# A change to a kernel

A Trainium2 kernel in raw Bass. Each change is traced through the code before it is run; then its result is given, and at the end why.

## The inputs

From the reference program:

~~~python
D_MODEL = 1024
BATCH = 1
SEQ = 512
DEPTH = 1
ROPE_THETA = 500000.0
NORM_EPS = 1e-6
BLOCK_Q = 128
MLA_HEADS = 8
MLA_NOPE_DIM = 64
MLA_ROPE_DIM = 32
MLA_QK_DIM = MLA_NOPE_DIM + MLA_ROPE_DIM
MLA_V_DIM = 64
MLA_Q_RANK = 384
MLA_KV_RANK = 256
MLA_WIDTH = MLA_HEADS * MLA_V_DIM
DIFF_HEADS = 4
DIFF_HEAD_DIM = 64
DIFF_V_DIM = 2 * DIFF_HEAD_DIM
DIFF_ROT_DIM = DIFF_HEAD_DIM // 4
DIFF_QK_WIDTH = DIFF_HEADS * 2 * DIFF_HEAD_DIM
DIFF_WIDTH = DIFF_HEADS * DIFF_V_DIM
N_BRANCHES = 2
IN_SIZES = (MLA_Q_RANK, MLA_KV_RANK, MLA_ROPE_DIM, DIFF_QK_WIDTH, DIFF_QK_WIDTH, DIFF_WIDTH, N_BRANCHES * D_MODEL)
IN_WIDTH = MLA_Q_RANK + MLA_KV_RANK + MLA_ROPE_DIM + 2 * DIFF_QK_WIDTH + DIFF_WIDTH + N_BRANCHES * D_MODEL
FFN_HIDDEN = ((-(-8 * D_MODEL // 3) + 255) // 256) * 256
CHUNK = 64
EPS = 1e-6
ATT_HEADS = 16
ATT_KV_HEADS = 2
HEAD_DIM = 64
ATT_GROUP = ATT_HEADS // ATT_KV_HEADS
ATT_WIDTH = ATT_HEADS * HEAD_DIM
KV_WIDTH = ATT_KV_HEADS * HEAD_DIM
def setup_inputs(seed=0):
    out = dict(first_inputs(seed))
    for name, value in second_inputs(seed + 1).items():
        if name != "x":
            out[name + "_2"] = value
    return out
def setup_inputs(seed=0):
    import zlib
    import numpy as np
    out = dict(_drawn_inputs(seed))
    spreads = {}
    factors = {'norm_mix_g': 3.063,
     'b_gate': 3.195,
     'mla_q_norm_g': 8.0,
     'mla_kv_norm_g': 8.0,
     'diff_lambda_k1': 8.0,
     'diff_lambda_q2': 8.0,
     'diff_subln_g': 6.647,
     'norm_ffn_g': 3.972,
     'norm_final_g': 2.842,
     'norm_g_2': 3.021,
     'b_merge_2': 24.562,
     'att_sinks_2': 64.0,
     'sg_b_2': 2.905,
     'sg_ln_g_2': 8.0,
     'sg_ln_b_2': 29.666}
    for name, (base, spread) in spreads.items():
        noise = np.random.default_rng([zlib.crc32(name.encode()), seed]).standard_normal(out[name].shape)
        drawn = base * np.exp(spread * noise) if base else spread * noise
        out[name] = __import__('jax').numpy.asarray(drawn.astype(out[name].dtype))
    for name, factor in factors.items():
        out[name] = (out[name] * factor).astype(out[name].dtype)
    return out
~~~

## The kernel

This version passes the check below. Parts that the changes do not touch are left out, as marked.

~~~python
import math
from contextlib import ExitStack
import concourse.bass as bass
from concourse import mybir
ALU = mybir.AluOpType
ACT = mybir.ActivationFunctionType
AX = mybir.AxisListType
F32 = mybir.dt.float32
F32R = mybir.dt.float32r
I32 = mybir.dt.int32
P = 128
S = 512
TT = S // P
D = 1024
KD = D // P
# ... lines 16 to 35 left out
COUNTS = [("lat", 4), ("dv", 2), ("qn", 2), ("qp", 1), ("kn", 2), ("mv", 1), ("dk", 2), ("dq", 2),
# ... lines 37 to 39 left out
          ("sgo", 4), ("wo", 7)]
# ... lines 41 to 55 left out
SUM_SLOT = {"out": {"P6": 0, "P7": 1, "P4": 0}, "prod0": {"P6": 0, "P5": 1, "P7": 2, "P4": 0}, "wo": {"P6": 0, "P7": 1, "P4": 0}}
SUM_SLOT["prod1"] = SUM_SLOT["prod0"]
SUM_LOADS = {"out": 0, "prod0": 6, "prod1": 14, "wo": 22}
SUM_WHOLE = {"out": {"P7": 4, "P6": 5, "P4": 6}, "prod0": {"P7": 6, "P5": 6, "P6": 7, "P4": 8}, "wo": {"P7": 4, "P6": 5, "P4": 6}}
SUM_WHOLE["prod1"] = SUM_WHOLE["prod0"]
GROUPED = ("out", "prod0", "prod1", "wo")
ORDER = {n: ("P1", "P2", "P6", "P7", "P5", "P4", "P3") if n == "out" else PRODUCTS for n in GROUPED}
PRODUCT = {U0[n] + i: (n, p) for n in GROUPED for i, p in enumerate(ORDER[n])}
SUMMED_AT = {n: 4 * i for i, n in enumerate(GROUPED)}
SUM_HI_AT = {"out": 0, "prod0": 4, "prod1": 16, "wo": 28}
# ... lines 66 to 76 left out
AT_AT = H_AT + KF - PLAIN0
SG_AT = AT_AT + KD
Y_AT = SG_AT + KD
# ... lines 80 to 137 left out
def mla_tiles(p):
    h, ts = p // 3, MLA_TILES[p % 3]
    at = [P * sum(t + 1 for t in ts[:i]) for i in range(len(ts))]
    return [(4 * h + t, t, slice(a, a + P * (t + 1))) for t, a in zip(ts, at)]
# ... lines 142 to 159 left out
def build(nc, A):
    with ExitStack() as ctx:
# ... lines 162 to 185 left out
        tmp = keep("tmp", [P, 2, S])
# ... lines 187 to 213 left out
        with ExitStack() as b2:
# ... lines 215 to 223 left out
            gu = b2keep("gu", [P, KD, S])
# ... lines 225 to 256 left out
        def row_scratch(i):
            return (tmp if i < 3 else last_sum)[:, :, :]
# ... lines 259 to 317 left out
        merged, chunk_hi_made, chunk_lo_made, silu_made, h_made = sems(
            "merged chunk_hi_made chunk_lo_made silu_made h_made")
        x_gained, down_squared, x3_made = sems("x_gained down_squared x3_made")
        (sum_landed, half_made, p1_kept, product_kept, s_summed, op_hi_made, op_made) = sems(
            "sum_landed half_made p1_kept product_kept s_summed op_hi_made op_made")
# ... lines 323 to 331 left out
        t1_landed, sm_summed = sems("t1_landed sm_summed")
        (y_sum, fin_squared, pre_made, fin_rooted, fin_made, fin_made_act) = sems(
            "y_sum fin_squared pre_made fin_rooted fin_made fin_made_act")
# ... lines 335 to 345 left out
        def quarter(n, half, side):
            m, k0 = {"out": (wout, 0), "wo": (wo2, 0)}.get(n) or (w_down, 8 * int(n[-1]))
            return m[:, k0 + half:k0 + 8:2, 512 * side:512 * side + 512]
        def raw_sum(u):
            n, p = PRODUCT[u]
            if p == "P5" and n in ("out", "wo"):
                return stage[:, u % 2, :] if n == "out" else t1_y[:, :]
            return {"out": osum, "wo": tsum}.get(n, sums)[:, SUM_SLOT[n][p], :]
# ... lines 354 to 411 left out
        def _(sp):
# ... lines 413 to 487 left out
            for u in range(U0["q2"], U0["wo"]):
# ... lines 489 to 502 left out
            u = U0["wo"]
# ... lines 504 to 525 left out
        def _(pool):
# ... lines 527 to 530 left out
            pool.memset(tmp[:, 0, 0:P], 0.0).then_inc(pool_chain, 1)
            pool.memset(tmp[:, 1, :], 0.0).then_inc(pool_chain, 1)
            pool.memset(halfpi, math.pi / 2).then_inc(pool_chain, 1)
            pool.wait_ge(pool_chain, 4)
            pool.affine_select(out=tmp[:, 0, 0:P], in_=tmp[:, 0, 0:P], compare_op=ALU.is_ge, fill=NEG, base=0,
                               pattern=[[-1, P]], channel_multiplier=1).then_inc(consts_made, 1)
            wv = tmp[:, 1, :].rearrange("p (e n) -> p e n", e=2)
# ... lines 538 to 543 left out
            G = nc.gpsimd
            linked = [4]
            def linked_after(ins):
                linked[0] += 1
                ins.then_inc(pool_chain, 1)
                pool.wait_ge(pool_chain, linked[0])
            pool.wait_ge(sincos_made, 2)
            pool.wait_ge(xr_spread, 1)
            pool.wait_ge(lat_scaled, 2 * TT)
            for i in range(2):
                linked_after(G.tensor_tensor(rope_d[:, i, :], rope_d[:, i, :], xr_b[:, :], ALU.mult))
            for n in range(2 * DH):
                dst = dk[:, n, :] if n < DH else dq[:, n % 2, :]
                t = tmp[:, n % 2, :]
                pool.wait_ge(d_swapped, n + 1)
                linked_after(G.tensor_tensor(dst, dst, rope_d[:, 0, :], ALU.mult))
                linked_after(G.tensor_tensor(t, t, rope_d[:, 1, :], ALU.mult))
                G.tensor_tensor(dst, dst, t, ALU.add).then_inc(d_roped, 1)
            v, y, t = diff_var, diff_rstd, diff_nt
            for hd in range(DH):
                pool.wait_ge(o_squared, TT * (hd + 1))
                linked_after(G.tensor_scalar(v, diff_ssq, 1.0 / DV, EPS, ALU.mult, ALU.add))
                if hd:
                    pool.wait_ge(o_scaled, TT * hd)
                linked_after(G.tensor_scalar(y.bitcast(I32), v.bitcast(I32), -0.5, float(0x5f3759df),
                                             ALU.mult, ALU.add))
                for step in range(3):
                    linked_after(G.tensor_tensor(t, y, y, ALU.mult))
                    linked_after(G.tensor_tensor(t, t, v, ALU.mult))
                    linked_after(G.tensor_scalar(t, t, -0.5, 1.5, ALU.mult, ALU.add))
                    if step < 2:
                        linked_after(G.tensor_tensor(y, y, t, ALU.mult))
                    else:
                        G.tensor_tensor(y, y, t, ALU.mult).then_inc(diff_rstd_made, 1)
                        pool.wait_ge(diff_rstd_made, hd + 1)
            def block_into(out, signal, n, half, side, add=False):
                out = out.rearrange("p (k n) -> p k n", k=4)
                (pool.dma_start(out, quarter(n, half, side), accum_op=ALU.add) if add else
                 pool.dma_start(out, quarter(n, half, side))).then_inc(signal, 16)
            u = U0["out"]
            pool.wait_ge(diff_pv_done, 4 * DH)
            for i in range(2):
                block_into(osum[:, i, :], sum_landed, "out", 0, 1)
            pool.wait_ge(sum_landed, 16 * 2)
            for i in range(2):
                block_into(osum[:, i, :], sum_landed, "out", 1, 1, add=True)
            pool.wait_ge(sum_landed, 16 * 4)
            block_into(osum[:, 0, :], sum_landed, "out", 0, 0, add=True)
            pool.wait_ge(w_landed[u % 2], landed_count(u + 4))
            block_into(stage[:, u % 2, :], t1_landed, "out", 0, 1, add=True)
            pool.wait_ge(w_lo_made, unit_of("out", "P6") + 1)
            pool.wait_ge(sum_landed, 16 * 5)
            block_into(osum[:, 0, :], sum_landed, "out", 1, 0, add=True)
            for g in range(GROUPS):
                n = f"prod{g}"
                pool.wait_ge(w_lo_made, ffn_unit(1) + 1 if g == 0 else unit_of("prod0", "P4") + 1)
                block_into(sums[:, 2, :], sum_landed, n, 0, 1)
                block_into(sums[:, 0, :], sum_landed, n, 0, 1)
                block_into(sums[:, 1, :], sum_landed, n, 0, 0)
                pool.wait_ge(sum_landed, 16 * (SUM_LOADS[n] + 3))
                block_into(sums[:, 2, :], sum_landed, n, 1, 1, add=True)
                block_into(sums[:, 0, :], sum_landed, n, 1, 1, add=True)
                block_into(sums[:, 1, :], sum_landed, n, 0, 1, add=True)
                pool.wait_ge(sum_landed, 16 * (SUM_LOADS[n] + 6))
                block_into(sums[:, 0, :], sum_landed, n, 0, 0, add=True)
                pool.wait_ge(w_lo_made, unit_of(n, "P6") + 1)
                pool.wait_ge(sum_landed, 16 * (SUM_LOADS[n] + 7))
                block_into(sums[:, 0, :], sum_landed, n, 1, 0, add=True)
            pool.wait_ge(consts_landed, 80)
            for p in range(WIN_STEPS + 2):
                if p < WIN_PIECES:
                    h, c = window_head(p % 8, 0), 2 * (p % 4)
                    j = 16 * (p // 8 % 2) + h
                    pool.wait_ge(win_max_made, p + 1)
                    G.tensor_tensor(dsink[:, c:c + 2], sinkb[:, h:h + 3:2], nm2[:, j:j + 3:2], ALU.add
                                    ).then_inc(sink_diff, 1)
                if 1 <= p <= WIN_PIECES:
                    q = p - 1
                    j0, c = 0 if q // 8 else P, 2 * (q % 4)
                    pool.wait_ge(rden_made, q + 1)
                    G.tensor_scalar(prob2[:, q % 4, 256 + j0:512], prob2[:, q % 4, 256 + j0:512], rden2[:, c + 1:c + 2],
                                    None, ALU.mult).then_inc(win_p_ready, 1)
                for u, m in WIN_STREAM.banks.get(p - 1, ()):
                    n = 2 * (u - U0["zs"]) + m
# ... lines 628 to 633 stand in the diff
                block_into(tsum[:, i, :], sum_landed, n, 0, 1)
# ... lines 635 to 646 stand in the diff
        @block.scalar
        def _(act):
            act.dma_start(rows[0:ROWS[0][1], :], row_source(ROWS[0][0])).then_inc(first_row_landed, 16)
            act.wait_ge(ident_made, 1)
            nc.scalar.activation(fin_root[:, 5:6], ident[:, 0:1], ACT.Copy)
            def hi(u):
                s = u % 2
                src, k, w = unit_source(u)
                raw = stage[:, s, 0:k * w]
                if u in PRODUCT and src is None:
                    n, p = PRODUCT[u]
                    raw = raw_sum(u)
                    if p == "P5" and n in ("out", "wo"):
                        act.wait_ge(t1_landed, 16 if n == "out" else 48)
                    else:
                        act.wait_ge(sum_landed, 16 * (SUM_LOADS[n] + SUM_WHOLE[n][p]))
                else:
                    act.wait_ge(w_landed[s], landed_count(u))
                if u >= 2:
                    act.wait_ge(w_used, u - 1)
                nc.scalar.activation(w_hi[:, s, 0:k * w], raw, ACT.Copy).then_inc(w_hi_made, 1)
            def bank(u, b):
                g, m = group_of(u) + b // 2, b % 2
                by, count = FULL[g, m]
                if by == "first":
                    act.wait_ge(first_bank_full, count)
                else:
                    act.wait_ge(w_used, count)
                return ps_mm[:, 2 * pair_of(g) + m, :]
            def hi_half(u, h):
                s = u % 2
                src, k, w = unit_source(u)
                act.wait_ge(w_landed[s], landed_count(u))
                if u >= 2:
                    act.wait_ge(w_used, u - 1)
                n = k * w // 2
                ins = nc.scalar.activation(w_hi[:, s, h * n:(h + 1) * n], stage[:, s, h * n:(h + 1) * n], ACT.Copy)
                if h:
                    ins.then_inc(w_hi_made, 1)
            def squares(src, out, acc, signal):
                nc.scalar.activation(out, src, ACT.Square, accum_out=acc).then_inc(signal, 1)
            def norm_hi_chunk(row, base, k):
                act.wait_ge(norm_turned, base + k + 1)
                nc.scalar.activation(act_hi[:, k, :], side_bank(k), ACT.Copy, scale=gain(row, k)).then_inc(norm_hi, 1)
            def norm_hi_chunks(row, base):
                for k in range(KD):
                    norm_hi_chunk(row, base, k)
            def gate_bank(u, m, c):
                g = (gates, gates_b)[c // 8][:, c % 8, :]
                act.wait_ge(bank_free, freed(u, m))
                nc.scalar.activation(g, g, ACT.Tanh, scale=0.5,
                                     bias=hcol[:, ROW0["b_gate"] + c:ROW0["b_gate"] + c + 1]).then_inc(gates_made, 1)
            def diff_bank(u, m):
                n = 2 * (u - U0["dk"]) + m
                if n < DH:
                    nc.scalar.activation(dk[:, n, :], bank(u, m), ACT.Copy).then_inc(bank_free_act, 1)
                else:
                    if n >= DH + 2:
                        act.wait_ge(qd_lo_made, 2 * (n - DH - 1))
                    nc.scalar.activation(dq[:, n % 2, :], bank(u, m), ACT.Copy, scale=DD ** -0.5
                                         ).then_inc(bank_free_act, 1)
            def diff_q_hi(hd):
                act.wait_ge(d_roped, DH + hd + 1)
                for e in range(2):
                    rr = slice(e * DD, e * DD + DD)
                    nc.scalar.activation(qd[rr, 2 * hd + e, :], dq[rr, hd % 2, :], ACT.Copy).then_inc(qd_hi_made, 1)
            def diff_k_hi(hd):
                act.wait_ge(d_roped, hd + 1)
                act.wait_ge(s_full, 6 * hd + 6)
                nc.scalar.activation(kd_hi[:, 2 * hd, :], dk[:, hd, :], ACT.Copy).then_inc(kd_hi_made, 1)
            def part_squares(i, t, kind, src, out, signal):
                c = 8 * kind + 4 * i + t
                squares(src[:, t, 512 * i:512 * i + 512], out, part[:, c:c + 1], signal)
            def first_pair(m, signal):
                nc.scalar.activation(act_hi[:, 0, 2 * m * P:2 * (m + 1) * P].rearrange("p (t n) -> p t n", t=2),
                                     ps_mm[:, 2 * m:2 * m + 2, 0:P], ACT.Copy, scale=col[:, 0:1]).then_inc(signal, 1)
            def first_chunk(k):
                cc = slice(QR * k, QR * k + QR)
                act.wait_ge(first_landed[k], 16)
                nc.scalar.activation(w_hi[:, 0, cc], stage[:, 0, cc], ACT.Copy
# ... lines 727 to 741 left out
            for t in range(TT):
# ... lines 743 to 746 left out
                squares(x_in[:, t, :], tmp[:, :, :].rearrange("p a n -> p (a n)"), ssq[:, 12 + t:13 + t], norm_squared)
# ... lines 748 to 755 left out
            def latent_squares(n, t, a, b):
# ... lines 757 to 759 left out
                squares(lat[:, t, a:b], tmp[:, 0, 0:b - a], ssq[:, 4 * (n // 4) + t:4 * (n // 4) + t + 1], lat_squared)
# ... lines 761 to 798 left out
            for p in range(MLA_STEPS + 3):
                if p > LAG and (p - LAG - 1) % 3 == 2 and p - LAG - 1 < NP:
                    h = (p - LAG - 1) // 3
                    rr = slice((h % 2) * MV, (h % 2) * MV + MV)
# ... lines 803 to 919 left out
            def ffn_squares(n, t):
# ... lines 921 to 925 left out
                part_squares(n, t, 0, res, tmp[:, t % 2, :], norm_squared)
# ... lines 927 to 945 left out
            for j in range(KF // 2):
# ... lines 947 to 962 left out
                if j < 4 * GROUPS:
# ... lines 964 to 968 left out
                    act.wait_ge(s_summed, j + 1)
# ... lines 970 to 975 left out
            def down_squares(n, t):
                for kind in range(2):
# ... lines 978 to 986 left out
                    squares(src, tmp[:, kind, :], part[:, c:c + 1], down_squared)
# ... lines 988 to 1002 left out
            for i in range(4):
                if i:
                    hi(uq2 + i + 2)
                for m in range(2):
                    n = 2 * i + m
                    act.wait_ge(q2_roped, n + 1)
                    for e in range(2):
                        rr = slice(e * AD, e * AD + AD)
                        nc.scalar.activation(q_split[rr, 2 * n + e, :], prob2[rr, m, :], ACT.Copy
                                             ).then_inc(q2_hi_made, 1)
            def z_bank(u, m):
# ... lines 1014 to 1017 left out
                nc.scalar.activation(tmp[:, m, :], gu[:, n, :], ACT.Tanh, scale=0.5
# ... lines 1019 to 1071 left out
            for i in range(4):
                u = U0["u2"] + i
                hi(u + 1)
                for m in range(2):
                    c = 2 * i + m
                    act.wait_ge(bank_free, freed(u, m))
                    nc.scalar.activation(tmp[:, m, :], tmp[:, m, :], ACT.Gelu).then_inc(gelu_made, 1)
# ... lines 1079 to 1089 left out
            for t in range(TT):
                nc.scalar.activation(tmp[:, :, :].rearrange("p a n -> p (a n)"), vs[:, t, :], ACT.Square,
# ... lines 1092 to 1106 left out
            for g in range(8):
# ... lines 1108 to 1111 left out
                nc.scalar.activation(at_hi[:, g, :], tmp[:, g % 2, :], ACT.Copy).then_inc(chunk_hi_made, 1)
                sig_bank(u, m, gu, g, ROW0["b_merge_2"] + 8 + g)
            def sums_hi(i):
                act.wait_ge(s_summed, SUMMED_AT["wo"] - 4 + i + 1)
                nc.scalar.activation(sy_hi[:, i, :, :].rearrange("p a n -> p (a n)"),
                                     tmp[:, :, :].rearrange("p a n -> p (a n)"), ACT.Copy).then_inc(op_hi_made, 1)
            for i in range(4):
# ... lines 1119 to 1122 left out
                for m in range(2):
                    c = 2 * i + m
                    if c == KD - 1:
                        hi(U0["wo"] + 1)
                    act.wait_ge(y_sum, c + 1)
                    nc.scalar.activation(act_hi[:, c, :], gu[:, c, :], ACT.Copy).then_inc(chunk_hi_made, 1)
            sums_hi(3)
            def fin_squares(i, t):
                pos = FIN_SQUARES.index((i, t))
                p = ("P2", "P4")[t // 2] if i == 0 else ("P3", "P5")[t // 2]
                act.wait_ge(product_kept, kept_at("wo", p) + t % 2 + 1)
                part_squares(i, t, 0, res, tmp[:, t % 2, :], fin_squared)
                act.wait_ge(fin_squared, pos + 1)
            nc.scalar.activation(fin_root[:, 4:5], halfpi, ACT.Sqrt)
            u = U0["wo"]
            keep_first("wo", 0, p1_y)
            hi(u + 2)
            keep_first("wo", 1, p1_y)
# ... lines 1141 to 1171 left out
        def _(dve):
            V = nc.vector
            chain = [0]
            def link(ins):
                chain[0] += 1
                ins.then_inc(dve_chain, 1)
                return chain[0]
            def after(n):
                dve.wait_ge(dve_chain, n)
# ... lines 1181 to 1239 left out
            def first_pair(m, signal):
                cc = slice(2 * m * P, 2 * (m + 1) * P)
# ... lines 1242 to 1245 left out
            def first_chunk(k):
                cc = slice(QR * k, QR * k + QR)
# ... lines 1248 to 1259 left out
            V.tensor_copy(causal_r[:, :], tmp[:, 0, 0:P]).then_inc(masks_made, 1)
            V.tensor_copy(window_r[:, :, :], tmp[:, 1, :].rearrange("p (e n) -> p e n", e=2)).then_inc(masks_made, 1)
# ... lines 1262 to 1331 left out
            rr = slice(MN, MQ)
            src = side_bank(5)[MN:MQ, :]
            t = tmp[rr, 1, :]
            after(link(V.stream_shuffle(t, src, swap16)))
            after(link(V.tensor_tensor(t, t, rope_m[rr, 1, :], ALU.mult)))
            after(link(V.tensor_tensor(tmp[rr, 0, :], src, rope_m[rr, 0, :], ALU.mult)))
            after(link(V.tensor_tensor(tmp[rr, 0, :], tmp[rr, 0, :], t, ALU.add)))
            for h in range(MH):
                V.tensor_copy(km[MN:MQ, h, :], tmp[rr, 0, :]).then_inc(kpe_spread, 1)
# ... lines 1341 to 1345 left out
            def rope_bank(u, m, dst, tab, swap, scale=1.0, signal=None, count=None):
                src = bank(u, m)
                t = tmp[:, m, :]
# ... lines 1349 to 1387 left out
            def diff_q_lo(hd):
                for e in range(2):
                    rr, other = slice(e * DD, e * DD + DD), slice((1 - e) * DD, (1 - e) * DD + DD)
# ... lines 1391 to 1398 left out
            for p in range(MLA_STEPS + 3):
# ... lines 1400 to 1415 left out
                if p > LAG and (p - LAG - 1) % 3 == 2 and p - LAG - 1 < NP:
                    h = (p - LAG - 1) // 3
                    rr = slice((h % 2) * MV, (h % 2) * MV + MV)
# ... lines 1419 to 1424 left out
                for u, m in MLA_STREAM.banks.get(p, ()):
# ... lines 1426 to 1429 left out
                    V.stream_shuffle(tmp[:, n % 2, :], dk[:, n, :] if n < DH else dq[:, n % 2, :], swap8
# ... lines 1431 to 1506 left out
            def merge_lo(c):
                dve.wait_ge(chunk_hi_made, MERGED_AT + c + 1)
                V.scalar_tensor_tensor(out=mg_lo[:, c, :], in0=gates[:, c, :], scalar=0.5,
                                       in1=mg_hi[:, c, :].bitcast(F32), op0=ALU.mult, op1=ALU.subtract
                                       ).then_inc(chunk_lo_made, 1)
            def merged_sums(i):
                even, odd, a, b, out = gates[:, 2 * i, :], gates[:, 2 * i + 1, :], slice(0, 2 * P), slice(2 * P, S), row_scratch(i)
                dve.wait_ge(merged, 2 * i + 2)
                if 0 < i < 3:
                    dve.wait_ge(op_made, i)
                if i == 3:
                    dve.wait_ge(w_used, U0["out"])
                link(V.tensor_tensor(out[:, 1, a], even[:, a], even[:, b], ALU.subtract))
                after(link(V.tensor_tensor(out[:, 0, a], even[:, b], odd[:, b], ALU.subtract)))
                after(link(V.tensor_tensor(out[:, 0, b], out[:, 0, a], even[:, a], ALU.subtract)))
                V.tensor_tensor(out[:, 1, b], odd[:, a], out[:, 0, b], ALU.add).then_inc(sm_summed, 1)
            def merged_sums_lo(i):
                dve.wait_ge(op_hi_made, i + 1)
                dve.wait_ge(chunk_lo_made, MERGED_AT + 2 * i + 2)
                V.scalar_tensor_tensor(out=sm_lo[:, i, :, :].rearrange("p a n -> p (a n)"),
                                       in0=row_scratch(i).rearrange("p a n -> p (a n)"), scalar=0.5,
                                       in1=sm_hi[:, i, :, :].bitcast(F32).rearrange("p a n -> p (a n)"),
                                       op0=ALU.mult, op1=ALU.subtract).then_inc(op_made, 1)
# ... lines 1530 to 1566 left out
            right, left, up, down = slice(512, D), slice(0, 512), slice(0, 2), slice(2, 4)
# ... lines 1568 to 1611 left out
            def spread_p1():
                dve.wait_ge(p1_kept, 2 * GROUPS + 2)
                dve.wait_ge(product_kept, 12 * GROUPS + 12)
                right, left = slice(512, D), slice(0, 512)
                for tt, cc, op in ((slice(0, 2), right, ALU.subtract), (slice(2, 4), right, ALU.subtract),
                                   (slice(2, 4), left, ALU.add)):
                    link(V.tensor_tensor(res[:, tt, cc], res[:, tt, cc], xacc[:, :, :], op))
                after(chain[0])
            def operands(j):
# ... lines 1621 to 1625 left out
                V.tensor_tensor(ssum[:, 3, :], sl[:, 1, 0:2 * P], ssum[:, 1, :], ALU.add).then_inc(s_summed, 1)
# ... lines 1627 to 1632 left out
                dve.wait_ge(s_summed, j + 1)
                V.tensor_tensor(s_lo[:, pr, S1:S4 + 1, :], ssum[:, :, :], s_hi[:, pr, S1:S4 + 1, :].bitcast(F32),
                                ALU.subtract).then_inc(op_made, 1)
            for j in range(KF // 2):
                ug, g = ffn_unit(2 * j), group_behind(j)
                uu = ffn_unit(2 * j + 1)
                if 0 < j <= 4 * GROUPS:
                    dve.wait_ge(op_made, SUMMED_AT["prod0"] + j)
# ... lines 1641 to 1647 left out
                for m in range(2):
                    V.tensor_tensor(tmp[:, m, :], bank(uu, m), xr_b[:, :], ALU.mult).then_inc(bank_free, 1)
                    dve.wait_ge(bank_free, freed(uu, m))
                    dve.wait_ge(silu_made, 2 * j + m + 1)
                    V.tensor_tensor(sl[:, m, :], sl[:, m, :], tmp[:, m, :], ALU.mult).then_inc(h_made, 1)
                    if j >= 4 * GROUPS:
                        c = 2 * j + m - PLAIN0
                        dve.wait_ge(chunk_hi_made, H_AT + c + 1)
                        V.tensor_tensor(h_lo[:, c, :], sl[:, m, :], h_hi[:, c, :].bitcast(F32), ALU.subtract
                                        ).then_inc(chunk_lo_made, 1)
# ... lines 1658 to 1672 left out
            def down_gains(n, tokens=slice(0, TT)):
                for t in range(TT)[tokens]:
                    gain_row(n, t, slice(512 * n, 512 * n + 512))
# ... lines 1676 to 1682 left out
            down_rows(0, slice(0, TT))
# ... lines 1684 to 1687 left out
            down_rows(1, slice(0, 2))
            down_gains(0)
            down_rows(1, slice(2, 3))
            down_gains(1, slice(0, 2))
            down_rows(1, slice(3, 4))
            down_gains(1, slice(2, 4))
# ... lines 1694 to 1710 left out
            def q_rests(n):
                for e in range(2):
                    rr, other = slice(e * AD, e * AD + AD), slice((1 - e) * AD, (1 - e) * AD + AD)
# ... lines 1714 to 1735 left out
            halves = (slice(0, AD), slice(AD, 2 * AD))
# ... lines 1737 to 1771 left out
            for p in range(WIN_STEPS + 2):
                if p > LAG + 1 and (p - LAG - 1) % 2 == 0 and p - LAG - 1 <= NP:
# ... lines 1774 to 1778 left out
                    for odd in range(2):
                        rr = slice(odd * AD, odd * AD + AD)
                        g = gz[rr, c0:c0 + 2, b * P:b * P + P]
                        V.tensor_tensor(g, ps_o[rr, 256 * odd:256 * odd + 256].rearrange("p (c n) -> p c n", c=2), g,
# ... lines 1783 to 1805 left out
                    V.tensor_tensor(keys(pt2_lo[:, q % 2, :]), keys(ps_t[:, :]), keys(pt2_hi[:, q % 2, :].bitcast(F32)),
                                    ALU.subtract).then_inc(win_pt_lo_made, 1)
                for u, m in WIN_STREAM.banks.get(p, ()):
                    normed(gu[:, 2 * (u - U0["zs"]) + m, :], u, m)
                for h in range(2):
                    for u in WIN_STREAM.started(p - 3 - h):
                        lo_half(u + 1, h)
            for i in range(4):
                u = U0["u2"] + i
                lo(u + 1)
                for m in range(2):
                    dve.wait_ge(z_gated, KD) if i == 0 else dve.wait_ge(u_gated, 2 * i + m - 1)
                    normed(tmp[:, m, :], u, m)
                for m in range(2):
                    c = 2 * i + m
                    dve.wait_ge(gelu_made, c + 1)
                    V.scalar_tensor_tensor(out=gu[:, c, :], in0=tmp[:, m, :], scalar=0.5, in1=gu[:, c, :],
                                           op0=ALU.mult, op1=ALU.mult).then_inc(u_gated, 1)
                for c in (2 * i, 2 * i + 1):
                    dve.wait_ge(chunk_hi_made, AT_AT + c + 1)
                    V.tensor_tensor(at_lo[:, c, :], gz[:, c, :], at_hi[:, c, :].bitcast(F32), ALU.subtract
                                    ).then_inc(chunk_lo_made, 1)
            for i in range(4):
                u = U0["vs"] + i
                lo(u + 1)
                for t in range(TT if i % 2 else 0):
                    n = 4 * (i // 2) + t
                    dve.wait_ge(gelu_made, 8 + n + 1)
                    V.tensor_reduce(vsum[:, n:n + 1], vs[:, t, 512 * (i // 2):512 * (i // 2) + 512], AX.X, ALU.add
                                    ).then_inc(bank_free, 1)
            dve.wait_ge(bank_free, freed(U0["ga"] - 1, 3))
            after(link(V.tensor_reduce(mean, vsum[:, 0:8].rearrange("p (i t) -> p t i", i=2), AX.X, ALU.add)))
            after(link(V.tensor_scalar(mean, mean, 1.0 / D, None, ALU.mult)))
            V.tensor_scalar(nmean, mean, -1.0, None, ALU.mult).then_inc(vs_summed, 1)
            lo(U0["ga"] + 1)
            def layer_norm(t):
                c0 = link(V.tensor_scalar(vs[:, t, :], vs[:, t, :], mean[:, t:t + 1], rstd[:, t:t + 1], ALU.subtract,
                                          ALU.mult))
                after(c0)
                after(link(V.tensor_tensor(vs[:, t, :], vs[:, t, :], lng_b[:, :], ALU.mult)))
                V.tensor_tensor(vs[:, t, :], vs[:, t, :], lnb_b[:, :], ALU.add).then_inc(vs_normed, 1)
            dve.wait_ge(vs_squared, TT)
            rsqrt(TT, 1.0 / D)
            dve.wait_ge(ln_landed, 32)
            for i in range(4):
                u = U0["ga"] + i
                if i:
                    lo(u + 1)
                layer_norm(i)
                dve.wait_ge(chunk_lo_made, AT_AT + KD)
                for m in range(2):
                    normed(gz[:, 2 * i + m, :], u, m)
            for i in range(4):
                u = U0["att"] + i
                lo(u + 1)
                for m in range(2):
                    c = 2 * i + m
                    dve.wait_ge(sig_made, c + 1)
                    V.tensor_tensor(gz[:, c, :], bank(u, m), gz[:, c, :], ALU.mult).then_inc(bank_free, 1)
            dve.wait_ge(sgb_landed, 16)
            for g in range(8):
                if g % 2 == 0:
                    lo(U0["gs"] + g // 2 + 1)
                dve.wait_ge(mix_full, g + 1)
                tb = tmp[:, g % 2, :]
                if g >= 2:
                    dve.wait_ge(chunk_lo_made, SG_AT + g - 1)
                after(link(V.tensor_tensor(tb.rearrange("p (b n) -> p b n", b=TT),
                                           side_bank(g).rearrange("p (b n) -> p b n", b=TT),
                                           sgb_b[:, g:g + 1, :].broadcast_to([P, TT, P]), ALU.add)))
                V.tensor_tensor(tb, tb, gu[:, g, :], ALU.mult).then_inc(mix_gated, 1)
                dve.wait_ge(chunk_hi_made, SG_AT + g + 1)
                V.tensor_tensor(at_lo[:, g, :], tb, at_hi[:, g, :].bitcast(F32), ALU.subtract).then_inc(chunk_lo_made, 1)
                normed(gu[:, g, :], U0["gs"] + g // 2, g % 2)
            def chunk_lo(c):
                dve.wait_ge(chunk_hi_made, Y_AT + c + 1)
                V.tensor_tensor(act_lo[:, c, :], gu[:, c, :], act_hi[:, c, :].bitcast(F32), ALU.subtract
                                ).then_inc(chunk_lo_made, 1)
            def sums_lo(i):
                dve.wait_ge(op_hi_made, SUM_HI_AT["wo"] + i + 1)
# ... lines 1886 to 1900 stand in the diff
                if i:
                    sums_lo(i - 1)
                for m in range(2):
                    c = 2 * i + m
                    dve.wait_ge(sig_made, KD + c + 1)
                    V.tensor_tensor(gu[:, c, :], bank(u, m), gu[:, c, :], ALU.mult).then_inc(bank_free, 1)
                    dve.wait_ge(bank_free, freed(u, m))
# ... lines 1908 to 1914 stand in the diff
            lo(U0["wo"] + 2)
            def fin_norm(t0, n):
                ts = slice(t0, t0 + n)
                v, y, sq = var[:, 4 + t0:4 + t0 + n], rstd[:, ts], newton[:, ts]
                made = 4 if t0 == 2 else 5 + t0
                last = part[:, ts] if t0 >= 2 else part[:, 4 + t0:4 + t0 + n]
                dve.wait_ge(fin_squared, 4 + (2 if t0 == 2 else 3 + t0))
                link(V.scalar_tensor_tensor(out=v, in0=last, scalar=1.0 / D, in1=var[:, ts], op0=ALU.mult, op1=ALU.add))
                dve.wait_ge(fin_rooted, made - 2)
                after(link(V.reciprocal(y, fin_root[:, ts])))
                after(link(V.tensor_tensor(sq, y, y, ALU.mult)))
                after(link(V.scalar_tensor_tensor(out=sq, in0=sq, scalar=-0.5, in1=v, op0=ALU.mult, op1=ALU.mult)))
                V.scalar_tensor_tensor(out=y, in0=sq, scalar=1.5, in1=y, op0=ALU.add, op1=ALU.mult
                                       ).then_inc(rstd_made, 1)
            def scale_right(t):
                dve.wait_ge(product_kept, kept_at("wo", "P5" if t >= 2 else "P3") + t % 2 + 1)
                dve.wait_ge(rstd_made, 4 if t >= 2 else 5 + t)
                V.scalar_tensor_tensor(out=res[:, t, right], in0=res[:, t, right], scalar=rstd[:, t:t + 1],
                                       in1=final_g[:, right], op0=ALU.mult, op1=ALU.mult).then_inc(fin_made, 1)
            def gain_left(t):
                dve.wait_ge(product_kept, kept_at("wo", "P2" if t < 2 else "P4") + t % 2 + 1)
                V.tensor_tensor(gained(t, 0), res[:, t, left], final_g[:, left], ALU.mult).then_inc(x_gained, 1)
            def first_parts(t0, parts, n):
                dve.wait_ge(fin_squared, 2 * n)
                V.tensor_scalar(var[:, t0:t0 + 2], parts, 1.0 / D, EPS, ALU.mult, ALU.add).then_inc(pre_made, 1)
                dve.wait_ge(pre_made, n)
            u = U0["wo"]
            keep_product("wo", "P6")
            dve.wait_ge(p1_kept, 2 * GROUPS + 4)
            spread(p1_y, down, left, ALU.add)
            lo(u + 3)
            keep_product("wo", "P2")
            spread(p1_y, down, right, ALU.subtract)
            lo(u + 4)
            keep_product("wo", "P7")
            dve.wait_ge(product_kept, kept_at("wo", "P6") + 2)
            spread(p1_y, up, right, ALU.subtract)
            lo(u + 5)
            keep_product("wo", "P5")
            dve.wait_ge(fg_landed, 16)
            gain_left(0)
            lo(u + 6)
            gain_left(1)
            first_parts(0, part[:, 0:2], 1)
            first_parts(2, part[:, 6:8], 2)
            keep_product("wo", "P4")
            gain_left(2)
            gain_left(3)
            fin_norm(2, 2)
            keep_product("wo", "P3", (0,))
            scale_right(2)
            scale_right(3)
            keep_product("wo", "P3", (1,))
            fin_norm(0, 1)
            fin_norm(1, 1)
            scale_right(0)
            scale_right(1)
        @block.tensor
        def _(pe):
            T = nc.tensor
            PASSES = ((0, 0), (0, 1), (1, 0))
            def bank_due(g, m):
                if g >= 2:
                    if g - 2 in ACT_FREED:
                        pe.wait_ge(bank_free_act, act_freed(g - 2, m))
                    else:
                        pe.wait_ge(bank_free, dve_freed(g - 2, m))
            def unit(u, s, bank_slot, due, kind, k, w, acts, a=0, b=None, chunk_waits=None, w_by_chunk=False,
                     begin_chunk=None):
                per = 3 * k if kind == "F" else 6 * k
                b = 2 * per if b is None else b
                if a == 0 and not w_by_chunk:
                    pe.wait_ge(w_lo_made, u + 1)
                order = range(a, b)
                if chunk_waits is not None:
                    order = sorted(order, key=lambda n: (n % (3 * k)) // 3)
                    due(0)
                    due(1)
                full_at = [max(i for i, n in enumerate(order) if n // per == m) if any(n // per == m for n in order)
                           else None for m in range(2)]
# ... lines 1995 to 2142 left out
            for p in range(MLA_STEPS):
# ... lines 2144 to 2164 left out
                if q >= 0:
# ... lines 2166 to 2171 left out
                    hh = slice((h // 2) * 2 * MV, (h // 2 + 1) * 2 * MV)
# ... lines 2173 to 2255 left out
            def product(u, between=None):
# ... lines 2257 to 2261 left out
                for j, ks in parts:
# ... lines 2263 to 2274 left out
                    for kk in ks:
                        if n in ("out", "wo") and p in ("P1", "P2"):
                            pe.wait_ge(chunk_lo_made, (MERGED_AT if n == "out" else Y_AT) + 2 * kk + (1 if p == "P1" else 2))
                        else:
                            pe.wait_ge(op_made, 4 * GROUPED.index(n) + kk + 1)
# ... lines 2280 to 2328 left out
            for i in range(4):
                if i < 2:
                    pe.wait_ge(chunk_lo_made, H_AT + sum(DOWN_K[0][:i + 1]))
# ... lines 2332 to 2365 left out
            for p in range(WIN_STEPS):
                if p < NP:
# ... lines 2368 to 2372 left out
                    ends = slice(0, 4, 3) if b else slice(3, 4)
# ... lines 2374 to 2418 left out
            pe.wait_ge(chunk_lo_made, AT_AT + KD)
# ... lines 2420 to 2422 left out
            for g in range(8):
                if g >= 4:
                    pe.wait_ge(chunk_lo_made, SG_AT + g - 3)
# ... lines 2426 to 2430 left out
            pe.wait_ge(chunk_lo_made, SG_AT + 8)
            for i in range(4):
                straight(U0["sgo"] + i, "F", (at_hi, at_lo))
            for u in range(U0["wo"], NU):
# ... lines 2435 to 2470 left out
~~~

## The check

Each version is built for the chip and then run in the instruction-level simulator with its race detector on. The run must end, and the outputs must be finite and agree with the reference within bounds. A version can fail by a data race, a semaphore race, a deadlock, NaN or inf, wrong values, a read of memory that it has not written, or a refusal by the build. The simulator fills memory that was never written with NaN and refuses most reads of bytes that still belong to an earlier tile. The race detector takes semaphore waits and drains, with what follows from them, as order. Queue order serves between TensorE's matmuls and transposes, except in the row-tile case below; on another engine it does not order a compute instruction's write after an earlier compute instruction's read, whatever the distance. It also counts as data races, when nothing orders them, two engines on one PSUM bank and 32-partition quadrant, reads included; two matmuls from different row tiles of one tiling mode into one bank and quadrant; and two Pool instructions in which different Q7 cores both read or both write the same 16 partitions, the cores being counted from each operand's start partition. A wait on an engine's compute instruction covers its earlier compute instructions. Most reads of SBUF or PSUM bytes last written under another tensor's name are refused, padding included.

## Change 1, to the kernel above

~~~diff
--- before.py
+++ after.py
@@ -628,6 +628,17 @@
                     pool.wait_ge(z_tanh, n + 1)
                     linked_after(G.tensor_scalar(tmp[:, m, :], tmp[:, m, :], 1.0, None, ALU.add))
                     G.tensor_tensor(gu[:, n, :], tmp[:, m, :], gu[:, n, :], ALU.mult).then_inc(z_gated, 1)
+            def row_sums(i):
+                even, odd, a, b = gu[:, 2 * i, :], gu[:, 2 * i + 1, :], slice(0, 2 * P), slice(2 * P, S)
+                pool.wait_ge(y_sum, 2 * i + 2)
+                if i:
+                    pool.wait_ge(op_made, SUMMED_AT["wo"] + i)
+                else:
+                    pool.wait_ge(chunk_lo_made, SG_AT + KD)
+                linked_after(G.tensor_tensor(tmp[:, 1, a], even[:, a], even[:, b], ALU.subtract))
+                linked_after(G.tensor_tensor(tmp[:, 0, a], even[:, b], odd[:, b], ALU.subtract))
+                linked_after(G.tensor_tensor(tmp[:, 0, b], tmp[:, 0, a], even[:, a], ALU.subtract))
+                G.tensor_tensor(tmp[:, 1, b], odd[:, a], tmp[:, 0, b], ALU.add).then_inc(s_summed, 1)
             n, loads = "wo", SUM_LOADS["wo"]
             pool.wait_ge(mix_gated, 8)
             for i in range(2):
@@ -635,12 +646,16 @@
             pool.wait_ge(sum_landed, 16 * (loads + 2))
             for i in range(2):
                 block_into(tsum[:, i, :], sum_landed, n, 1, 1, add=True)
+            row_sums(0)
             pool.wait_ge(sum_landed, 16 * (loads + 4))
             block_into(tsum[:, 0, :], sum_landed, n, 0, 0, add=True)
+            row_sums(1)
             pool.wait_ge(s_summed, SUMMED_AT["wo"] - 4 + 2)
             block_into(t1_y[:, :], t1_landed, n, 0, 0)
+            row_sums(2)
             pool.wait_ge(t1_landed, 32)
             block_into(t1_y[:, :], t1_landed, n, 0, 1, add=True)
+            row_sums(3)
             pool.wait_ge(w_lo_made, unit_of(n, "P6") + 1)
             pool.wait_ge(sum_landed, 16 * (loads + 5))
             block_into(tsum[:, 0, :], sum_landed, n, 1, 0, add=True)
@@ -1886,15 +1901,6 @@
                 V.tensor_tensor(sy_lo[:, i, :, :].rearrange("p a n -> p (a n)"), tmp[:, :, :].rearrange("p a n -> p (a n)"),
                                 sy_hi[:, i, :, :].bitcast(F32).rearrange("p a n -> p (a n)"), ALU.subtract
                                 ).then_inc(op_made, 1)
-            def row_sums(i):
-                even, odd, a, b = gu[:, 2 * i, :], gu[:, 2 * i + 1, :], slice(0, 2 * P), slice(2 * P, S)
-                dve.wait_ge(y_sum, 2 * i + 2)
-                if i:
-                    dve.wait_ge(op_made, SUMMED_AT["wo"] + i)
-                link(V.tensor_tensor(tmp[:, 1, a], even[:, a], even[:, b], ALU.subtract))
-                after(link(V.tensor_tensor(tmp[:, 0, a], even[:, b], odd[:, b], ALU.subtract)))
-                after(link(V.tensor_tensor(tmp[:, 0, b], tmp[:, 0, a], even[:, a], ALU.subtract)))
-                V.tensor_tensor(tmp[:, 1, b], odd[:, a], tmp[:, 0, b], ALU.add).then_inc(s_summed, 1)
             for i in range(4):
                 u = U0["sgo"] + i
                 lo(u + 1)
@@ -1908,7 +1914,6 @@
                     V.tensor_tensor(gu[:, c, :], gu[:, c, :], gz[:, c, :], ALU.add).then_inc(y_sum, 1)
                     if c < KD - 1:
                         chunk_lo(c)
-                row_sums(i)
             lo(U0["wo"] + 1)
             chunk_lo(KD - 1)
             sums_lo(3)
~~~

### Trace

1. The diff, hunk by hunk.
- Hunk 1: `row_sums` is defined on Pool. It reads `gu[:, 2i]` and `gu[:, 2i+1]`, writes four quarters of `tmp`, waits on `y_sum`, `op_made` and (new, i = 0) `chunk_lo_made`, and increments `pool_chain` and `s_summed`.
- Hunk 2: calls `row_sums(0..3)` between the "wo" DMAs on Pool (`sum_landed`, `t1_landed`, `s_summed`, `t1_y`, `tsum`).
- Hunk 3: the DVE `row_sums` goes, with its waits and `dve_chain` links.
- Hunk 4: the DVE call `row_sums(i)` goes.

2. Constants. `SUMMED_AT` = out 0, prod0 4, prod1 8, wo 12. `s_summed` gets one increment per `operands(j)`, j < 4·GROUPS. With prod0 and prod1 that is 8, which matches `SUMMED_AT["wo"] - 4`. `row_sums(0..3)` bring it to 9, 10, 11, 12. `sums_hi(i)` waits for 9+i. `op_made` stands at 12 before `sums_lo(0)`, which makes 13; `row_sums(1)` waits for 13, `row_sums(3)` for 15. The counts agree.

3. Legality and values. `gu` and `tmp` come from `b2keep` and `keep`, and Pool already runs `G.tensor_tensor(gu[:, n, :], tmp[:, m, :], gu[:, n, :], ALU.mult)`, so both are SBUF operands. All operands span partitions 0 to 127, so each Q7 core stays on its own 16. The four expressions are character for character the old ones; a = 0:256, b = 256:512.

4. Pool against Pool. The Trainium skill, GPSIMD Engine Reference, warns that consecutive Pool instructions are no barrier. The first three ops use `linked_after`, so op 3 reads `tmp[:, 0, a]` and op 4 reads `tmp[:, 0, b]` behind a wait. Op 4 has no link. Does `row_sums(i+1)` overwrite what it reads? `row_sums(1)` waits `op_made` 13, from `sums_lo(0)`, which waits `op_hi_made` 29, from `sums_hi(0)`, which waits `s_summed` 9, op 4's own increment. That chain closes it for every i. `linked` continues from the value the z loop left.

5. First write of `tmp` in `row_sums(0)`. Who touched `tmp` last? The gating loop: for g = 6, 7 DVE writes `tb`, ACT reads `tmp[:, g % 2, :]` into `at_hi`, and DVE reads `tb` for `at_lo` with `.then_inc(chunk_lo_made, 1)`. The g = 7 increment is number SG_AT+8, and `pool.wait_ge(chunk_lo_made, SG_AT + KD)` asks for exactly that. It covers earlier DVE work, and ACT's read through `dve.wait_ge(chunk_hi_made, SG_AT + g + 1)`. Pool's own z writes are covered by `dve.wait_ge(z_gated, KD)` upstream. Closed.

6. Later trips on `tmp`. `sums_hi(i)` reads after `s_summed` 9+i. `sums_lo(i)` reads after `op_hi_made`, which follows from that. `row_sums(i+1)` writes after `op_made` 13+i, which covers both reads. After the last trip, `fin_squares` writes `tmp` on ACT behind `product_kept` from DVE, whose `keep_product("wo", ...)` follows `sums_lo(3)` in the DVE stream; the body of `keep_product` is left out, and this edge is unchanged.

7. Reads of `gu`. Pool waits `y_sum` 2, 4, 6, 8, incremented by the DVE add into `gu[:, c, :]`. Does anything write chunks 2i, 2i+1 afterwards? In the printed lines, DVE and ACT only read them (`chunk_lo`, the `act_hi` copy). The line closes it.

8. Waits lost on DVE. `dve.wait_ge(y_sum, 2i+2)` and `dve.wait_ge(op_made, 12+i)` are gone. `chunk_lo(c)` reads `gu[:, c]` after `chunk_hi_made`, and ACT made that behind `act.wait_ge(y_sum, c + 1)`; c = 7 likewise. The `op_made` wait guarded only the `tmp` writes, which moved. The later `after(link(...))` calls count from `chain` and stay consistent.

9. Progress, trips 0 to 2. `row_sums(0)` needs `y_sum` 2 from DVE trip 0, which needs `lo(sgo+1)`, `sig_made` and PE banks, none from the later Pool stream in the printed lines. DVE trip 1: `sums_lo(0)` needs `op_hi_made` 29, hence `sums_hi(0)`. The place of `sums_hi(i-1)` in ACT's loop is left out (1119 to 1122); `sums_hi(3)` after the loop fits the same shift as `sums_lo`. Then `y_sum` 4 frees `row_sums(1)`. Between them Pool waits `sum_landed` 16·26, met by its own DMAs. Trip 2 runs alike: `op_made` 14, `y_sum` 6.

10. Progress, last trip. Does `row_sums(3)` sit behind something that needs it? Before it Pool waits `t1_landed` 32, its own DMA. It needs `y_sum` 8 and `op_made` 15, both from DVE trip 3: `lo(wo)`, `sums_lo(2)`, the adds. `lo(wo)` needs ACT's `hi(wo)`. If that unit takes a raw sum, it needs `sum_landed` 22+4 or 22+5, or `t1_landed` 48, all issued before `row_sums(3)`. ACT's `hi(wo+1)` at c = 7 needs the same set and `w_used`. Only P4 (22+6) lies behind `row_sums(3)`, and `keep_product("wo", "P4")` after `lo(u + 6)` puts it late. `PRODUCTS` is left out; the first `keep_product` names P6 after `keep_first`, which suggests P1, P6, P2, P7, P5, P4, P3. With P6 at wo+1, `sum_landed` 27 comes from the DMA issued before `row_sums(1)`. `w_lo_made` for P6 comes from `lo(wo+1)`, before `sums_lo(3)`, which needs only `s_summed` 12. No cycle forms.

11. The `t1_y` load. `pool.wait_ge(s_summed, 10)` formerly carried DVE history up to `row_sums(1)`. Is less covered now? The old increment covered DVE through the add for c = 3 and `chunk_lo(3)`. Pool now holds `y_sum` 4 and `op_made` 13: DVE through the add for c = 3, including `bank(u, m)` for sgo+1 and `sums_lo(0)`. Missing is only `chunk_lo(3)`, which reads `gu`, `act_hi` and writes `act_lo`. `act_lo` is used afterwards, so it does not plausibly share bytes with `t1_y`. The allocation of `t1_y` is left out.

12. Semaphores. Can different increments meet one wait? `s_summed` now has two producers. DVE's eight precede `y_sum` 2 in its stream, and a wait on that instruction covers them, so Pool's increments follow all eight. The waits at values up to 8 by ACT and DVE precede instructions that Pool's `y_sum` and `chunk_lo_made` waits reach transitively. `chunk_lo_made` and `op_made` have DVE as the sole printed producer. Does Pool issue a `sum_landed` DMA before ACT's lower waits pass? That relation only gains order: the DMAs now sit behind more waits. The wait for 26 still precedes the 27th DMA, and the wait for 27 the 28th.

13. Readers downstream of `s_summed`. `sums_hi(i)` writes `sy_hi[:, i]` and formerly inherited DVE history via `s_summed`. It now inherits `y_sum` 2i+2, short only of `chunk_lo(2i+1)`, as in step 11, and that instruction does not name `sy_hi`.

14. Weighing. No printed line shows a race, a cycle or a changed value. The riskiest new access is Pool's first write to `tmp[:, 1, a]` in `row_sums(0)`, closed by `pool.wait_ge(chunk_lo_made, SG_AT + KD)`. The remaining doubt is shared bytes under `t1_y` or `sy_hi`, and the unit order. The forecast is a pass.

Verdict before the run: it passes the check (chance of passing: 82 in 100).

### Result

The version failed with a data race.

~~~text
RaceCondition: Single-core race (core 0)
WRITE(t1_y) without proper synchronization with prior op READ(gu) which is DVE instruction #1173, but this WRITE is only synchronized with DVE instructions through #1172. The current op is SDMA packets on SWDGE queue 0 (qPoolDynamic) engines 0,1,2,3,4,5,6,7,8,9,10,11,12,13,14,15 (#28 on engine 0).
Prior Instruction I-5070 : DVE TensorTensor wait:S[chunk_hi_made]>=34 out=[dt.float32r@act_lo_set+1536:[[4096, 128], [1, 512]]] in=[dt.float32@gu_set+1536:[[4096, 128], [1, 512]], dt.float32@act_hi_set+1536:[[4096, 128], [1, 512]]] op=AluOpType.subtract  update:S[chunk_lo_made]++1
Current Instruction I-785 :  PL DMACopy wait:S[s_summed]>=10 out=[dt.float32@t1_y_set:[[2048, 128], [512, 4], [1, 512]]] in=[dt.float32@in_w_o_2_set:[[1024, 128], [262144, 4], [1, 512]]] queue=qPoolDynamic mode=Copy oob_is_err=True cce_op=AluOpType.bypass single_packet=False ant_dge_precooked=False  update:S[t1_landed]+=16
~~~

## Trying a fix

Step 11 named the uncovered reader. DVE #1173, `chunk_hi_made` 34, is `chunk_lo(3)`: its `gu` chunk at 1536 lies under the `t1_y` DMA, whose `s_summed` 10 reaches only #1172. Pool must also wait for `chunk_lo(3)`'s own `chunk_lo_made` increment, `Y_AT + 4`.

~~~diff
--- before.py
+++ after.py
@@ -652,4 +652,5 @@
             row_sums(1)
             pool.wait_ge(s_summed, SUMMED_AT["wo"] - 4 + 2)
+            pool.wait_ge(chunk_lo_made, Y_AT + 4)
             block_into(t1_y[:, :], t1_landed, n, 0, 0)
             row_sums(2)
~~~

The new wait covers `chunk_lo(3)` and, through its `chunk_hi_made` wait, ACT's copies of chunks 0 to 3; `s_summed` 10 keeps Pool's own reads covered. `chunk_lo(3)` follows `y_sum` 4 in DVE's trip 1 and needs nothing later on Pool, so no cycle forms. The main risk is a left-out load or write over `gu` chunks 4 to 7 that relied on DVE history and now misses Pool's reads. A pass is more likely. Chance of passing: 80 in 100.

The patched version passed the check.

The run confirms the patch as a cure: DVE's and ACT's reads of chunk 3 now precede the load, and `row_sums` stays on Pool. The patched version was not run on a chip. The cause's "must" is too strong, because a later DVE increment, such as `y_sum` 5, would cover `chunk_lo(3)` as well. The allocation of `t1_y` is left out, so its overlap with `gu` rests on the message.

## Why change 1 failed

The rule comes from the check: a wait on an engine's compute instruction covers that instruction and the engine's earlier compute instructions, never a later one. Before the change, DVE ran `row_sums(1)` after `chunk_lo(3)`, so the unchanged `s_summed` wait covered that read.

A chip is exposed too (not run). The Trainium skill, Trainium Architecture — The Big Picture, says engines synchronise only through semaphores, so an early DMA would leave weights in `act_hi`, or values made from weights in `act_lo`.

The trace in hindsight. Step 11 dismissed the gap with "`act_lo` is used afterwards, so it does not plausibly share bytes with `t1_y`." It tested only the written operand, although a DMA write also races with a read, and `gu` was never tested.

The printed code pointed at the overlap. The load's source is DRAM, so the old `s_summed` wait most likely guarded the destination. It names `row_sums(1)`, after which, before the change, no printed line used `gu` chunks 0 to 3 any more, and `block_into` writes 4 × 512 elements, the size of four chunks.

"Missing is only `chunk_lo(3)`" was also false: ScalarE's `act_hi` copy of chunk 3 lost its cover too. Step 7 is right that DVE and ACT only read the chunks afterwards, but it left out the `t1_y` load, which overwrites chunk 3.

Step 13 repeats the test by tensor name. The passing run shows no race on `sy_hi`, but a name does not settle shared bytes, and for i = 3 `chunk_lo(7)` was not lost, since it already followed `row_sums(3)`. Step 14 listed the doubt about `t1_y`, but ranked the first write to `tmp` as the riskiest access and forecast a pass.

To carry over. When the code that increments a semaphore moves to another engine, list the instructions that each wait no longer covers, on the old engine and on the engines that it had waited for. Test their reads as well as their writes against what the instructions behind the wait write, and their writes against what those read. Treat a wait in front of a plain DRAM load as a possible sign that the destination reuses bytes.
